# A change to a kernel

A Trainium2 kernel in Tile. Each change is traced through the code before it is run; then its result is given, and at the end why.

## The inputs

From the reference program:

~~~python
D_MODEL = 1024
BATCH = 1
SEQ = 256
DEPTH = 1
N_META = 16
CHUNK = 128
Q_BLOCK = 128
PAD = CHUNK - N_META
D_SSD = 2 * D_MODEL
SSD_HEAD_DIM = 64
H_SSD = D_SSD // SSD_HEAD_DIM
SSD_GROUPS = 4
D_STATE = 128
CONV_K = 4
CONV_DIM = D_SSD + 2 * SSD_GROUPS * D_STATE
H_ATT = 16
ATT_HEAD_DIM = 64
D_ATT = H_ATT * ATT_HEAD_DIM
N_COLS = D_SSD + CONV_DIM + H_SSD + D_ATT + 3 * D_ATT + H_ATT + 2 * D_MODEL
EPS = 1e-6
DEPTH_2 = 2
CONV_CH = 512
N_HEADS = 8
HEAD_DIM = 64
ATTN_CH = N_HEADS * HEAD_DIM
D_MIX = CONV_CH + ATTN_CH
D_IN = 2 * CONV_CH + 3 * ATTN_CH
CONV_K_2 = 31
GRID_W = 64
WIN_R = 8
WIN_C = 16
Q_CB = 16
N_CB = GRID_W // Q_CB
BAND_C = Q_CB + WIN_C
D_FF = 2816
N_EXPERTS = 8
TOP_K = 2
D_FF_EXPERT = 3584
MOE_BLK = 128
N_DENSE = (DEPTH_2 + 1) // 2
N_MOE = DEPTH_2 // 2
D_PLE = 256
LN_EPS = 1e-5
DEEPNORM_ALPHA = (2.0 * DEPTH_2) ** 0.25
DEEPNORM_BETA = (8.0 * DEPTH_2) ** -0.25
_drawn_inputs = setup_inputs
def setup_inputs(seed=0):
    out = dict(first_inputs(seed))
    for name, value in second_inputs(seed + 1).items():
        if name != "x":
            out[name + "_2"] = value
    return out
def setup_inputs(seed=0):
    import zlib
    import numpy as np
    out = dict(_drawn_inputs(seed))
    spreads = {}
    factors = {'b_in_2': 5.729,
     'conv_b_2': 5.953,
     'conv_ln_g_2': 7.331,
     'conv_ln_b_2': 14.11,
     'rpb_2': 64.0,
     'ple_gate_b_2': 25.535,
     'b_out_2': 3.403}
    for name, (base, spread) in spreads.items():
        noise = np.random.default_rng([zlib.crc32(name.encode()), seed]).standard_normal(out[name].shape)
        drawn = base * np.exp(spread * noise) if base else spread * noise
        out[name] = __import__('jax').numpy.asarray(drawn.astype(out[name].dtype))
    for name, factor in factors.items():
        out[name] = (out[name] * factor).astype(out[name].dtype)
    return out
~~~

## The kernel

This version passes the check below. Parts that the changes do not touch are left out, as marked.

~~~python
from contextlib import ExitStack
import numpy as np
import concourse.bass as bass
import concourse.tile as tile
from concourse import mybir
F32 = mybir.dt.float32
F32R = mybir.dt.float32r
BF16 = mybir.dt.bfloat16
I32 = mybir.dt.int32
AF = mybir.ActivationFunctionType
OP = mybir.AluOpType
AX = mybir.AxisListType
PSUM = bass.MemoryType.PSUM
P = 128
D = 1024
NT = 2
KD = 8
META = 16
TALL = META + NT * P
UNIT = 2048
HALVES = 2
RAW3 = 3
CKB = 1
NEG = -1e30
EPS = 1e-6
LN_EPS = 1e-5
ALPHA = 4.0 ** 0.25
FF = 2816
KF = FF // P
NE = 8
FE = 3584
NJ = FE // 512
def _kt(w):
    k, n = w.shape
    return w.reshape(k // P, P, n).transpose(1, 0, 2)
def _flat(a):
    return np.ascontiguousarray(a).reshape(P, -1)
def _cols(w):
    return [_flat(_kt(w[:, c:c + 256])) for c in range(0, w.shape[1], 256)]
def _rows(w, width):
    n = UNIT // width
    out = []
    for c in range(0, w.shape[1], width):
        t = _kt(w[:, c:c + width])
        out += [_flat(t[:, k:k + n]) for k in range(0, t.shape[1], n)]
    return out
O_Z, O_XS, O_B, O_C, O_DT, O_ZA, O_Q, O_K, O_V, O_F, O_G = (
# ... lines 48 to 53 left out
    def xbc(g):
        return (_cols(np.concatenate([w_in[:, O_B + P * g:O_B + P * (g + 1)],
                                      w_in[:, O_C + P * g:O_C + P * (g + 1)]], 1))
                + _cols(w_in[:, O_XS + 512 * g:O_XS + 512 * (g + 1)]))
# ... lines 58 to 69 left out
def _stream_mix(w, wo, pw, pg):
    u = _rows(pw, D)
    for c in range(0, 512, 256):
        u += _cols(w[:, c:c + 256]) + _cols(w[:, 512 + c:768 + c])
    for c in range(0, 512, 256):
        u += _cols(w[:, 1024 + c:1280 + c]) + _cols(w[:, 1536 + c:1792 + c])
    u += _rows(w[:, 2048:], 512)
    o = _rows(wo, 512)
    u += [o[1], o[3], o[0], o[2]]
    u += _rows(pg, 512)
    return u
def _stream_ffn(w1, w3, w2):
    u = []
    for c in range(0, FF, 256):
        u += _cols(w1[:, c:c + 256]) + _cols(w3[:, c:c + 256])
    t = np.concatenate([_kt(w2[:, :512]), _kt(w2[:, 512:])], 1)
    return u + [_flat(t[:, k:k + 4]) for k in range(0, 2 * KF, 4)]
def _stream_moe(w1, w3, w2):
    out = np.empty((NE, 6 * NJ, P, UNIT), np.float32)
    for e in range(NE):
        for j in range(NJ):
            c = slice(512 * j, 512 * j + 512)
            out[e, 6 * j:6 * j + 6] = (_rows(w1[e][:, c], 512) + _rows(w3[e][:, c], 512)
                                       + _rows(w2[e][c], 512))
    return out
def _consts():
    i = np.arange(P)
    ident = np.eye(P)
    tri = (i[:, None] <= i[None, :]) * 1.0
    stri = (i[:, None] < i[None, :]) * 1.0
    caus = np.where(i[None, :] > i[:, None], NEG, 0.0)
    sgn = np.where(i < 32, 1.0, -1.0)[:, None]
    iota = np.tile(i[None, :], (P, 1))
    e = np.arange(8)
    less = np.tile(((e[None, :] < e[:, None]) * 1.0).reshape(1, 64), (P, 1))
    return np.concatenate([ident, tri, stri, caus, sgn, iota, less], 1).astype(np.float32)
_, C_TRI, C_STRI, C_CAUS, C_SGN, C_IOTA, C_LESS = 0, 128, 256, 384, 512, 513, 641
N_CONST = 705
def _rpb_index():
    t = np.arange(256)
    r, c = t // 64, t % 64
    dr = r[None, :] - r[:, None] + 7
    dc = np.clip(c[None, :] - c[:, None] + 15, 0, 30)
    lo = np.clip(c - 8, 0, 48)[:, None]
    outside = (c[None, :] < lo) | (c[None, :] >= lo + 16)
    return dr, np.where(outside, 31, dc)
def _per_part(v):
    return np.ascontiguousarray(v.reshape(-1, P).T)
def _host(i):
# ... lines 119 to 137 left out
    for l in range(2):
        a["ws2"] += _stream_mix(g["w_in_2"][l], g["w_out_2"][l], g["ple_w_2"][l], g["ple_gate_w_2"][l])
        if l == 0:
            a["ws2"] += _stream_ffn(g["ffn_w1_2"][0], g["ffn_w3_2"][0], g["ffn_w2_2"][0])
        a["cols2"].append(np.concatenate(
            [_per_part(g["b_in_2"][l])] + [_per_part(g["conv_w_2"][l][t]) for t in range(31)]
            + [_per_part(g[n][l]) for n in ("conv_b_2", "conv_ln_g_2", "conv_ln_b_2")], 1))
        a["rows2"].append(np.stack([g[n][l] for n in ("b_out_2", "ln1_g_2", "ln1_b_2", "ple_gate_b_2",
                                                     "ln2_g_2", "ln2_b_2")]))
        t = np.pad(g["rpb_2"][l], ((0, 0), (0, 0), (0, 1)), constant_values=NEG)[:, dr, dc].reshape(4, 2, NT, P, NT * P)
        a["rpb"].append(t.transpose(0, 3, 1, 2, 4).reshape(4, P, 1024))
        a["pT"].append(_kt(np.ascontiguousarray(g["p_2"][l, 0].T)))
    a["ws2"], a["cols2"], a["rows2"], a["rpb"], a["pT"] = (
        np.stack(a[n]) for n in ("ws2", "cols2", "rows2", "rpb", "pT"))
# ... lines 152 to 155 left out
R_PRE, R_SSD, R_POST, R_AL = 0, 1024, 3072, 4096
def _steps(order):
    return [(e, order[:i].count(e)) for i, e in enumerate(order)]
def _moe_order(steps):
    out = []
    for i in range(len(steps) + 1):
        if i < len(steps):
            out += [(steps[i][0], 6 * steps[i][1] + t) for t in range(4)]
        if i:
            out += [(steps[i - 1][0], 6 * steps[i - 1][1] + t) for t in (4, 5)]
    return out
STEPS = _steps((0, 0, 0, 4, 0, 4, 0, 4, 0, 4, 0, 4, 4, 4) + (1, 5, 6, 7) * NJ + (2,) * NJ + (3,) * NJ)
WIDE = (1, 2, 3)
FIXED = [e for e, _ in _moe_order(STEPS)].index(4)
class Unit:
    def __init__(self, raw, parts, width):
        self.raw = raw.rearrange("p (k c) -> p k c", c=width)
        self.parts = [[t.rearrange("p (k c) -> p k c", c=width) for t in p] for p in parts]
        self.n = UNIT // width
    def __call__(self, k, c=slice(None)):
        i, k = divmod(k, self.n // len(self.parts))
        return [t[:, k, c] for t in self.parts[i]]
class Kern:
    def __init__(self, tc, ctx, A, nring=(3, 3)):
        self.tc, self.nc, self.A, self.ctx = tc, tc.nc, A, ctx
        nc = self.nc
        self.dram = ctx.enter_context(tc.tile_pool(name="dram", bufs=1, space=bass.MemoryType.DRAM))
        self.const = ctx.enter_context(tc.tile_pool(name="const", bufs=1))
        self.rawp = ctx.enter_context(tc.tile_pool(name="rawp", bufs=nring[0]))
        self.splp = ctx.enter_context(tc.tile_pool(name="splp", bufs=HALVES * nring[1]))
        self.small = ctx.enter_context(tc.tile_pool(name="small", bufs=2))
        self.ps = ctx.enter_context(tc.tile_pool(name="ps", bufs=1, space=PSUM))
        self.hold = ctx.enter_context(ExitStack())
        self.x1 = self.hold.enter_context(tc.tile_pool(name="hold", bufs=1, side="right")).tile([P, NT, D], F32, name="ha")
        self.raws, self.spls = [self.rawp] * nring[0], [self.splp] * (HALVES * nring[1])
        self.ahead, self.ready = 2, []
        self.srcs = [(A["ws"][i],) for i in range(A["ws"].shape[0])]
        self.srcs += [(A["ws2"][i],) for i in range(A["ws2"].shape[0])]
        if "wm" in A:
            self.srcs += [(A["wm"][0, u], e in WIDE) for e, u in _moe_order(STEPS)[:FIXED]]
    def load_ident(self):
        self.cst = self.const.tile([P, N_CONST], F32, name="cst")
        self.nc.scalar.dma_start(self.cst[:, :P], self.A["consts"][:, :P])
        self.ident = self.cst[:, :P]
    def load_consts(self):
# ... lines 201 to 205 left out
        self.ones = self.const.tile([P, P], F32, name="ones")
        nc.gpsimd.memset(self.ones, 1.0)
        self.identb = self.const.tile([P, P], BF16, name="identb")
        nc.vector.tensor_copy(self.identb, self.ident)
        self.nidentb = self.const.tile([P, P], BF16, name="nidentb")
        nc.vector.tensor_scalar(self.nidentb, self.ident, -1.0, None, op0=OP.mult)
        self.causb = self.const.tile([P, P], BF16, name="causb")
# ... lines 213 to 215 left out
    def bank(self, shape, name):
        return self.ps.tile(shape, F32, name=name, bufs=2 if name == "tp" else 3)
    def prepare(self, src, split=True):
        nc = self.nc
        raw = self.next_of(self.raws).tile([P, UNIT], F32, name="raw")
        nc.sync.dma_start(raw, src)
        out, w = [], UNIT // HALVES
        for i in range(HALVES if split else 0):
            splp = self.next_of(self.spls)
            hi = splp.tile([P, w], F32R, name="whi")
            lo = splp.tile([P, w], F32R, name="wlo")
            x = raw[:, w * i:w * i + w]
            nc.scalar.copy(hi, x)
            nc.vector.tensor_sub(lo, x, hi.bitcast(F32))
            out.append((hi, lo))
        return raw, out
    def next_of(self, pools):
        pools.append(pools.pop(0))
        return pools[-1]
    def rows_unit(self, width):
        while self.srcs and len(self.ready) <= self.ahead:
            self.ready.append(self.prepare(*self.srcs.pop(0)))
        return Unit(*self.ready.pop(0), width)
    def cols_unit(self):
        return self.rows_unit(256)
    def mm3(self, out, lhi, llo, rhi, rlo, start, stop):
        nc = self.nc
        nc.tensor.matmul(out, lhi, rhi, start=start, stop=False)
        nc.tensor.matmul(out, lhi, rlo, start=False, stop=False)
        nc.tensor.matmul(out, llo, rhi, start=False, stop=stop)
    def f_out(self, out, w, c, x, t0, t1):
        n = w.n
        for k in range(n):
            self.mm3(out, *w(k, slice(c, c + P)),
                     x[0][:, k, t0:t1], x[1][:, k, t0:t1], k == 0, k == n - 1)
    def t_out(self, outs, w, k0, x, t0, kall):
        n = w.n
        for tb in range(NT):
            for k in range(n):
                kk = k0 + k
                s = slice(t0 + tb * P, t0 + (tb + 1) * P)
                self.mm3(outs[tb], x[0][:, kk, s], x[1][:, kk, s], *w(k),
                         kk == 0, kk == kall - 1)
    def t_jobs(self, jobs, x, t0=0):
        for tb in range(NT):
            s = slice(t0 + tb * P, t0 + (tb + 1) * P)
            for outs, w, ks in jobs:
                for k, kk, start, stop in ks:
                    self.mm3(outs[tb], x[0][:, kk, s], x[1][:, kk, s], *w(k), start, stop)
    def split(self, hi, lo, src):
        self.nc.scalar.copy(hi, src)
        self.nc.vector.tensor_sub(lo, src, hi.bitcast(F32))
    def rstd(self, v, n=P):
        nc = self.nc
        y, t, p = (self.small.tile([P, 2], F32, name="rs_" + c)[:n, :v.shape[1]] for c in "ytp")
        nc.vector.tensor_scalar(y.bitcast(I32), v.bitcast(I32), -0.5, 1597463007.0,
                                op0=OP.mult, op1=OP.add)
        def vyy():
            if v.shape[1] == 1:
                nc.vector.scalar_tensor_tensor(t, y, v, y, op0=OP.mult, op1=OP.mult)
            else:
                nc.vector.tensor_mul(t, y, v)
                nc.vector.tensor_mul(t, t, y)
# ... lines 279 to 286 left out
    def row(self, pool, src, off, n, name, bufs=None, eng=None):
        t = pool.tile([P, n], F32, name=name, bufs=bufs)
        ap = bass.AP(tensor=src.tensor, offset=src.offset + off, ap=[[0, P], [1, n]])
        (eng or self.nc.scalar).dma_start(t, ap)
        return t
    def all_rows(self, src, r0, n, c0, width):
        w = src.shape[1]
        return bass.AP(tensor=src.tensor, offset=src.offset + r0 * w + c0, ap=[[0, P], [w, n], [1, width]])
    def rms_scale(self, x, n, width, scr, eps):
        nc = self.nc
        ss = self.small.tile([P, 1], F32, name="ss")[:n]
        nc.scalar.activation(scr, x, AF.Square, accum_out=ss)
        v = self.small.tile([P, 1], F32, name="ssv")[:n]
        nc.vector.tensor_scalar(v, ss, 1.0 / width, eps, op0=OP.mult, op1=OP.add)
        return self.rstd(v, n)
    def first_block(self):
        tc, nc, A = self.tc, self.nc, self.A
        with ExitStack() as ctx:
            ph = ctx.enter_context(tc.tile_pool(name="b1", bufs=1))
            u = (ph.tile([P, KD, TALL], F32R, name="uhi"), ph.tile([P, KD, TALL], F32R, name="ulo"))
            self.cols1 = ph.tile([P, 137], F32, name="cols1")
            with tc.tile_pool(name="dts", bufs=1, side="right") as rp:
                wdf = rp.tile([P, KD * 48], F32, name="wdf")
                al = rp.tile([P, 64], F32, name="al")
# ... lines 311 to 314 left out
            with tc.tile_pool(name="ssd", bufs=1, side="right") as sp:
                af = self.x1.rearrange("p a b -> p (a b)").rearrange("p (k t) -> p k t", t=NT * P)
                with tc.tile_pool(name="att", bufs=1) as ap:
# ... lines 318 to 322 left out
                yp = ctx.enter_context(tc.tile_pool(name="yT", bufs=1))
                y = (yp.tile([P, 16, NT * P], F32R, name="yhi"), yp.tile([P, 16, NT * P], F32R, name="ylo"))
                p1 = yp.tile([P, KD, NT * P], F32, name="p1")
                self.hgb = yp.tile([P, 16], F32, name="hgb")
# ... lines 327 to 334 left out
            self.rowp = self.hold.enter_context(tc.tile_pool(name="rows", bufs=1, side="right"))
            self.hctx = self.ctx.enter_context(ExitStack())
            self.hp = self.hctx.enter_context(tc.tile_pool(name="hT", bufs=1, side="right"))
            self.ple_load(0)
            with tc.tile_pool(name="mrg", bufs=1, side="right") as mp:
                return self.b1_merge(mp, yp, u, y, af, p1)
    def b1_gate(self, j, half, u, dst):
        w = self.cols_unit()
        for e in range(2):
            m = 8 * half + 2 * j + e
            acc = self.bank([P, NT * P], "acc")
            self.f_out(acc, w, e * P, u, META, TALL)
            self.nc.scalar.activation(dst[e], acc, AF.Tanh, scale=0.5, bias=self.hgb[:, m:m + 1])
    def b1_norm(self, u, others):
        tc, nc, A = self.tc, self.nc, self.A
        with tc.tile_pool(name="nrm", bufs=1, side="right") as pool:
            xs = []
            self.load_ident()
            xm = pool.tile([META, D], F32, name="xm")
            for tb in range(NT):
                x = pool.tile([P, D], F32, name=f"x{tb}")
# ... lines 356 to 363 left out
            for x, n, c0 in xs:
                xn = pool.tile([P, D], F32, name="xn", bufs=3)[:n]
# ... lines 366 to 374 left out
    def b1_dt(self, sc, rp, u, raw, al):
        tc, nc, A = self.tc, self.nc, self.A
        N = 48
        dsk = sc.tile([P, 32], F32, name="dsk")
        nc.vector.tensor_scalar(dsk, al[:, 32:], 0.5, None, op0=OP.mult)
        abc = rp.tile([P, 32], F32, name="abc")
        nc.scalar.activation(abc, al[:, 0:32], AF.Exp)
        nc.vector.tensor_scalar(abc, abc, -1.0, None, op0=OP.mult)
        with tc.tile_pool(name="dt", bufs=1, side="right") as pool:
            hi = pool.tile([P, KD, N], F32R, name="wdfh")
            lo = pool.tile([P, KD, N], F32R, name="wdfl")
# ... lines 386 to 389 left out
            sb = pool.tile([N, 1], F32, name="sb")
            nc.vector.tensor_mul(sb, self.cols1[:N, 0:1], self.sgn[:N])
            t = {n: pool.tile([N, TALL], F32, name="dt_" + n) for n in ("x", "e", "z", "q", "p")}
# ... lines 393 to 407 left out
            spt = rp.tile([P, 3, N], F32, name="spt")
# ... lines 409 to 413 left out
        adt = rp.tile([P, 3, 32], F32, name="adt")
# ... lines 415 to 431 left out
        acs = rp.tile([P, 3, 32], F32, name="acs")
        tot = rp.tile([P, 2, 32], F32, name="tot")
        nck = rp.tile([P, 3, 16], F32, name="nck")
# ... lines 435 to 439 left out
        dd = sc.tile([P, 2, 32], F32, name="dd")
# ... lines 441 to 446 left out
        cdec = sc.tile([P, 32], F32, name="cdec")
        nc.scalar.activation(cdec, tot[:, 1], AF.Exp)
        ea = sc.tile([P, 2, 32], F32, name="ea")
        nc.scalar.activation(ea, acs[:, 1:], AF.Exp)
        nc.vector.tensor_scalar(ea, ea, 0.5, None, op0=OP.mult)
        dth = sc.tile([P, 2, 32], F32, name="dth")
        nc.vector.tensor_scalar(dth, spt[:, 1:, :32], 0.125, None, op0=OP.mult)
        nacs = sc.tile([P, 2, 32], F32, name="nacs")
        nc.vector.tensor_scalar(nacs, acs[:, 1:], -1.0, None, op0=OP.mult)
        self.s = dict(nacs=nacs, dd=dd, cdec=cdec, ea=ea, dth=dth, dsk=dsk)
        nckn = rp.tile([P, 3, 16], F32, name="nckn")
        nc.vector.tensor_scalar(nckn[:M, 0], nck[:M, 0], -1.0, None, op0=OP.mult)
        nc.vector.tensor_scalar(nckn[:, 1:], nck[:, 1:], -1.0, None, op0=OP.mult)
        self.future = sc.tile([P, P], F32, name="future")
        nc.vector.tensor_scalar(self.future, tri, -NEG, NEG, op0=OP.mult, op1=OP.add)
        self.racs = self.dram.tile([32, NT * P], F32, name="racs")
        self.rnck = self.dram.tile([16, TALL], F32, name="rnck")
        for src, dst, n, ck in ((nckn, self.rnck, 16, cks),
# ... lines 465 to 468 left out
            t = rp.tile([32, TALL], F32, name="rows", bufs=2)[:n, :ck[-1][1]]
            nc.vector.tensor_copy(t, tp[:n, :ck[-1][1]])
            nc.scalar.dma_start(dst, t)
    def conv_tile(self, sp, ps, m, out):
        nc, c = self.nc, self.cols1
        w = [c[:, 25 + 24 * t + m:26 + 24 * t + m] for t in range(4)]
        acc = sp.tile([P, TALL], F32, name="cacc", bufs=2)
        nc.scalar.activation(acc, ps, AF.Identity, bias=c[:, 1 + m:2 + m], scale=w[3])
        for d in (1, 2, 3):
            nc.vector.scalar_tensor_tensor(acc[:, d:], ps[:, :TALL - d], w[3 - d], acc[:, d:],
                                           op0=OP.mult, op1=OP.add)
        th = sp.tile([P, TALL], F32, name="cth", bufs=1)
        nc.scalar.activation(th, acc, AF.Tanh, scale=0.5)
        nc.vector.scalar_tensor_tensor(out, th, 1.0, acc, op0=OP.add, op1=OP.mult)
    def b1_xbc(self, sp, g, u):
        nc = self.nc
        cks = ((0, META), (META, META + P), (META + P, TALL))
        bc = sp.tile([P, 2, TALL], F32, name="bc", bufs=2)
# ... lines 487 to 491 left out
        bt = sp.tile([P, 2, P], F32, name="bt", bufs=2)
# ... lines 493 to 498 left out
        for j in range(4):
# ... lines 500 to 503 left out
            x = sp.tile([P, TALL], F32, name="xf", bufs=4)
            self.conv_tile(sp, acc, 4 * g + j, x)
            xf.append(x)
        xt = sp.tile([P, 3, 512], F32, name="xt", bufs=2)
# ... lines 508 to 514 left out
    def b1_z(self, sp, g, u):
        nc = self.nc
        zw = sp.tile([P, NT, 512], F32, name="zw", bufs=2)
        zp = [self.bank([P, 512], "acc") for _ in range(NT)]
        for k0 in (0, 4):
            w = self.rows_unit(512)
            self.t_out(zp, w, k0, u, META, KD)
        for tb in range(NT):
            nc.scalar.activation(zw[:, tb], zp[tb], AF.Tanh, scale=0.5)
            nc.vector.scalar_tensor_tensor(zw[:, tb], zw[:, tb], 1.0, zp[tb], op0=OP.add, op1=OP.mult)
        return zw
    def b1_ssd(self, sp, g, parts, zw, y):
# ... lines 527 to 531 left out
        def hb(t, n=P):
            return t[:n, hs][:, :, None].to_broadcast([n, 8, 64])
        def v8(t):
            return t.rearrange("p (h d) -> p h d", d=64)
        xw = sp.tile([P, 512], F32, name="xw", bufs=1)
        h = [sp.tile([P, 512], F32, name=f"h{c}") for c in range(2)]
# ... lines 538 to 541 left out
        xw = sp.tile([P, 512], F32, name="xw", bufs=1)
# ... lines 543 to 547 left out
        for c in (1, 2):
# ... lines 549 to 551 left out
            seg = sp.tile([P, 8, P], F32, name="seg", bufs=3)
# ... lines 553 to 557 left out
            xd = sp.tile([P, 512], F32, name="xd", bufs=2)
# ... lines 559 to 565 left out
            yt = sp.tile([P, 512], F32, name="yt", bufs=2)
            t1 = sp.tile([P, 512], F32, name="xw", bufs=1)
            t2 = sp.tile([P, 512], F32, name="xw", bufs=1)
# ... lines 569 to 580 left out
    def b1_qkv(self, ap, g, u):
        nc = self.nc
        cks = ((0, META), (META, META + P), (META + P, TALL))
        q = ap.tile([P, 2, 2, NT * P], F32, name="q", bufs=2)
        nc.gpsimd.memset(q[64:, :, 0], 0.0)
        nc.gpsimd.memset(q[:64, :, 1], 0.0)
        k = ap.tile([P, 2, TALL], F32, name="k", bufs=2)
        v = ap.tile([P, 2, TALL], F32, name="v", bufs=1)
        vt = ap.tile([P, 3, 256], F32, name="vt", bufs=2)
        z = ap.tile([P, 2, NT * P], F32, name="z", bufs=2)
# ... lines 591 to 614 left out
    def b1_att(self, ap, g, q, k, vt, z, a):
        nc = self.nc
        last = None
        for hd in range(5):
            if hd < 4:
                new = self.b1_logits(ap, g, hd, q, k)
            if last:
# ... lines 622 to 632 left out
                pt = ap.tile([P, 3, P], F32, name="pt", bufs=2)
                pm = ap.tile([META, NT, P], F32, name="pm", bufs=2)
# ... lines 635 to 643 left out
    def b1_logits(self, ap, g, hd, q, k):
        nc = self.nc
        m, e = divmod(hd, 2)
        if hd == 0:
            self.ck = ap.tile([P, 4, TALL], F32, name="ck", bufs=CKB)
# ... lines 649 to 651 left out
        for tb in range(NT):
# ... lines 653 to 656 left out
            L = ap.tile([P, TALL], F32, name="L", bufs=4)[:, :n]
            mx = self.small.tile([P, 1], F32, name="mx", bufs=4)
            nc.vector.tensor_tensor_reduce(out=L, in0=sp, in1=ck[:, :n], scale=1.0, scalar=3e38,
                                           op0=OP.add, op1=OP.min, accum_out=mx)
            sm = self.small.tile([P, 1], F32, name="smx", bufs=4)
# ... lines 662 to 666 left out
    def b1_merge(self, mp, yp, u, y, af, p1):
        tc, nc, A = self.tc, self.nc, self.A
        T = NT * P
        a = self.transposed()
        self.split(a[0], a[1], af)
        mhi = mp.tile([P, KD, T], F32R, name="mhi")
        mlo = mp.tile([P, KD, T], F32R, name="mlo")
# ... lines 674 to 678 left out
        for j in range(4):
            ga = [mp.tile([P, T], F32, name="ga", bufs=4) for _ in range(2)]
# ... lines 681 to 691 left out
        outs = [[self.ps.tile([P, 512], F32, name="sm" if c * tb else "acc", bufs=3) for tb in range(NT)]
                for c in range(2)]
        gp = self.row(yp, A["rows1"], R_POST, D, "ylo", eng=nc.sync)
        xr = yp.tile([P, NT, D], F32, name="p1")
        for tb in range(NT):
            nc.sync.dma_start(xr[:, tb], A["x"][tb])
        ss = mp.tile([P, NT, 2], F32, name="ss2")
        scr = mp.tile([P, 512], BF16, name="scr")
        for some in ([(0, 0)], [(0, 4), (1, 0), (1, 4)]):
# ... lines 701 to 709 left out
        with tc.high_priority():
            for tb in range(NT):
                v = self.small.tile([P, 1], F32, name="ssv")
# ... lines 713 to 722 left out
    def layer_norm(self, x, out, g, b, n=D, eps=LN_EPS):
        nc = self.nc
        k = n // 512
        st = self.small.tile([P, 2, 6], F32, name="lnst")
        for j in range(k):
            nc.vector.bn_stats(st[:, j], x[:, 512 * j:512 * j + 512])
        mv = self.small.tile([P, 2], F32, name="lnmv")
        nc.vector.bn_aggr(mv, st[:, :k].rearrange("p a b -> p (a b)"))
        v = self.small.tile([P, 1], F32, name="lnv")
# ... lines 732 to 740 left out
    def to_f(self, h, tb, hT):
        for q in range(2):
            tp = self.bank([P, 4, P], "tp")
            for k in range(4):
                self.nc.tensor.transpose(tp[:, k], h[:, (4 * q + k) * P:(4 * q + k + 1) * P], self.ident)
            s = slice(tb * P, tb * P + P)
            self.split(hT[0][:, 4 * q:4 * q + 4, s], hT[1][:, 4 * q:4 * q + 4, s], tp)
    def rowk(self, src, off, name="row"):
        return self.row(self.rowp, src, off, D, "row", bufs=2)
    def second_block(self, hT, out):
        tc, nc = self.tc, self.nc
        keep = self.ctx.enter_context(tc.tile_pool(name="keep2", bufs=1))
        h, other = self.x1, keep.tile([P, NT, D], F32, name="hb")
        wr = keep.tile([P, KD * (NE + 2)], F32, name="wr")
        nc.scalar.dma_start(wr, self.A["wr"])
        self.gb = wr[:, KD * NE:]
        self.wr = tuple(keep.tile([P, KD, NE], F32R, name=n) for n in ("wrh", "wrl"))
# ... lines 758 to 767 left out
    def ple_load(self, l):
        T = NT * P
        pT = self.hp.tile([P, 2, T], F32, name="pT")
        self.nc.scalar.dma_start(pT, self.A["pT"][l])
        self.p = self.hp.tile([P, 2, T], F32R, name="phi"), self.hp.tile([P, 2, T], F32R, name="plo")
        self.split(*self.p, pT)
    def ple_prod(self, l):
        phi, plo = self.p
        self.pw = self.hp.tile([P, NT, D], F32, name="pw")
# ... lines 777 to 790 left out
    def transposed(self):
        return tuple(self.hp.tile([P, KD, NT * P], F32R, name=n) for n in ("hhi", "hlo"))
    def mix(self, l, h, hT, h1):
        tc, nc, A = self.tc, self.nc, self.A
        T = NT * P
        self.ple_prod(l)
        with ExitStack() as ctx:
            mp = ctx.enter_context(tc.tile_pool(name="mix", bufs=1, side="right"))
            cl = mp.tile([P, 156], F32, name="cols2")
            nc.scalar.dma_start(cl, A["cols2"][l])
            rows = [self.rowk(A["rows2"], (6 * l + j) * D) for j in range(3)]
            hb = mp.tile([P, 8], F32, name="hb")
            nc.vector.tensor_scalar(hb[:, :4], cl[:, 4:8], 0.5, None, op0=OP.mult)
            nc.vector.tensor_scalar(hb[:, 4:], cl[:, 8:12], 0.125, None, op0=OP.mult)
            u = mp.tile([P, 4, T + 30], F32, name="u")
            nc.gpsimd.memset(u[:, :, :15], 0.0)
            nc.gpsimd.memset(u[:, :, T + 15:], 0.0)
            cv = mp.tile([P, 4, T], F32, name="cv")
            for j in range(2):
                wa = self.cols_unit()
                wg = self.cols_unit()
                for e in range(2):
# ... lines 813 to 815 left out
                    a = mp.tile([P, T], F32, name="a", bufs=2)
# ... lines 817 to 819 left out
                    t = mp.tile([P, T], F32, name="gt", bufs=2)
                    nc.scalar.activation(t, pg, AF.Tanh, scale=0.5, bias=hb[:, m:m + 1])
                    nc.vector.scalar_tensor_tensor(u[:, m, 15:15 + T], t, 1.0, a, op0=OP.add, op1=OP.mult)
            q = mp.tile([P, 4, 2, T], F32, name="q")
            nc.gpsimd.memset(q[64:, :, 0], 0.0)
            nc.gpsimd.memset(q[:64, :, 1], 0.0)
            k = mp.tile([P, 4, T], F32, name="k")
            Ls = []
            def logits(hd):
                Ls.append(self.nb_logits(mp, hd, q, k, A["rpb"][l]))
# ... lines 830 to 846 left out
            v = mp.tile([P, NT, 512], F32, name="v")
# ... lines 848 to 853 left out
            cat = (mp.tile([P, KD, T], F32R, name="cathi"), mp.tile([P, KD, T], F32R, name="catlo"))
# ... lines 855 to 871 left out
            cn = mp.tile([P, NT, 512], F32, name="cn")
# ... lines 873 to 877 left out
            for m in range(4):
# ... lines 879 to 881 left out
                s = mp.tile([P, T], F32, name="cs", bufs=2)
                t = mp.tile([P, T], F32, name="ct", bufs=2)
# ... lines 884 to 889 left out
            outs = [[self.ps.tile([P, 512], F32, name="sm" if c * tb else "acc", bufs=3) for tb in range(NT)]
# ... lines 891 to 903 left out
    def nb_logits(self, mp, hd, q, k, rpb):
        nc = self.nc
        T = NT * P
        m, e = divmod(hd, 2)
        if e == 0:
            self.rb = mp.tile([P, 2, NT, T], F32, name="rb", bufs=2)
            nc.scalar.dma_start(self.rb.rearrange("p a b c -> p (a b c)"), rpb[m])
        out = []
        for tb in range(NT):
            sp = self.bank([P, T], "acc")
            nc.tensor.matmul(sp, q[:, m, e, tb * P:tb * P + P], k[:, m], start=True, stop=True)
            L = mp.tile([P, T], F32, name="L", bufs=6)
            mx = self.small.tile([P, 1], F32, name="mx", bufs=4)
# ... lines 917 to 919 left out
            sm = self.small.tile([P, 1], F32, name="smx", bufs=4)
# ... lines 921 to 925 left out
    def nb_out(self, mp, hd, L, v, cl, cat):
        nc = self.nc
        T = NT * P
# ... lines 929 to 936 left out
        pt = mp.tile([P, 2, T], F32, name="pt", bufs=2)
# ... lines 938 to 945 left out
    def ple(self, h, hT, r, pb):
        nc, A = self.nc, self.A
        with self.tc.tile_pool(name="ple", bufs=2, side="right") as pool:
            for c in range(2):
# ... lines 950 to 953 left out
                for tb in range(NT):
                    t = pool.tile([P, 512], F32, name="pg")
# ... lines 956 to 960 left out
    def dense(self, l, h, hT, h2):
        tc, nc, A = self.tc, self.nc, self.A
        T = NT * P
        with ExitStack() as ctx:
            fp = ctx.enter_context(tc.tile_pool(name="ffn", bufs=1, side="right"))
# ... lines 966 to 970 left out
            ghi = fp.tile([P, KF, T], F32R, name="ghi")
            glo = fp.tile([P, KF, T], F32R, name="glo")
            for j in range(FF // 256):
                w1 = self.cols_unit()
                w3 = self.cols_unit()
                for e in range(2):
# ... lines 977 to 979 left out
                    s = fp.tile([P, T], F32, name="s", bufs=3)
# ... lines 981 to 985 left out
            outs = [[self.ps.tile([P, 512], F32, name="sm" if c * tb else "acc", bufs=3) for tb in range(NT)]
# ... lines 987 to 1004 left out
    def moe(self, l, h, hT, out):
        tc, nc, A = self.tc, self.nc, self.A
        mm = nc.tensor.matmul
        with ExitStack() as ctx:
            raw2 = ctx.enter_context(tc.tile_pool(name="raw2", bufs=2))
            mp = ctx.enter_context(tc.tile_pool(name="moe", bufs=1))
            self.gat = ctx.enter_context(tc.tile_pool(name="gat", bufs=1))
            self.xgs, self.xns, self.ohs = [], [self.gat] * 2, [self.gat] * 2
            rctx = ctx.enter_context(ExitStack())
            raw3 = rctx.enter_context(tc.tile_pool(name="raw3", bufs=RAW3))
            self.raws = [raw2] * 2 + [raw3] * RAW3 + self.raws
            rctx2 = ctx.enter_context(ExitStack())
            rt = rctx2.enter_context(tc.tile_pool(name="rt", bufs=1))
            wrh, wrl = self.wr
            thi = mp.tile([P, NT, D], F32R, name="thi")
            tlo = mp.tile([P, NT, D], F32R, name="tlo")
            with tc.high_priority():
# ... lines 1022 to 1026 left out
                lt = rt.tile([NE, NT * P], F32, name="lt")
# ... lines 1028 to 1031 left out
                lg = rt.tile([P, NT, NE], F32, name="lg")
                nc.vector.tensor_copy(lg, lq)
                sel = rt.tile([P, NT, NE], F32, name="sel")
                for tb in range(NT):
                    gt = rt.tile([P, NE, NE], F32, name="gt", bufs=2)
                    eq = rt.tile([P, NE, NE], F32, name="eq", bufs=2)
# ... lines 1038 to 1051 left out
                pos = rt.tile([P, NT, NE], F32, name="pos")
                nc.vector.scalar_tensor_tensor(pos, pp[:, :2], 1.0, sel, op0=OP.add, op1=OP.mult)
                nc.vector.tensor_scalar(pos, pos, -1.0, None, op0=OP.add)
                mx = rt.tile([P, NT], F32, name="rmx")
                gs = rt.tile([P, NT], F32, name="rsum")
                gate = rt.tile([P, NT, NE], F32, name="gate")
# ... lines 1058 to 1064 left out
                cnt = rt.tile([P, NE], F32, name="cnt")
# ... lines 1066 to 1069 left out
            gt = rt.tile([P, NE, NE], F32, name="gt", bufs=2)
            eq = rt.tile([P, NE, NE], F32, name="eq", bufs=2)
            key = rt.tile([P, NE], F32, name="key")
# ... lines 1073 to 1076 left out
            rank = rt.tile([P, NE], F32, name="rank")
            nc.vector.tensor_reduce(rank, gt, axis=AX.X, op=OP.add)
            perm = rt.tile([P, NE, NE], F32, name="perm")
            nc.vector.tensor_tensor(perm, rank[:, None, :].to_broadcast([P, NE, NE]),
                                    iota[:, :, None].to_broadcast([P, NE, NE]), op=OP.is_equal)
            def choose(dst, src, ind, n):
                nc.vector.tensor_mul(eq[:, :n], ind, src[:, None, :].to_broadcast([P, n, NE]))
                nc.vector.tensor_reduce(dst, eq[:, :n], axis=AX.X, op=OP.add)
            whof = rt.tile([P, NE + 5], F32, name="whof")
            choose(whof[:, :NE], iota, perm, NE)
            caps = rt.tile([P, NE + 1], F32, name="caps")
# ... lines 1088 to 1091 left out
            ovf = rt.tile([P, NE + 1], F32, name="ovf")
# ... lines 1093 to 1096 left out
            order = rt.tile([P, NE + 1], F32, name="order")
            choose(order[:, :NE], ovf[:, :NE], self.less, NE)
            nc.vector.tensor_reduce(order[:, NE:], ovf[:, :NE], axis=AX.X, op=OP.add)
            ind = rt.tile([P, 4, NE + 1], F32, name="ind")
            for i in range(4):
                nc.vector.scalar_tensor_tensor(ind[:, i], order, float(i), ovf, op0=OP.is_equal, op1=OP.mult)
            def overflowing(dst, src):
                some = rt.tile([P, NE + 1], F32, name="some", bufs=2)
                nc.vector.tensor_copy(some[:, :NE], src)
                nc.vector.tensor_copy(some[:, NE:], src[:, 0:1])
                if dst[1] is not None:
                    nc.vector.tensor_sub(some, some, dst[1])
                each = rt.tile([P, 4, NE + 1], F32, name="each", bufs=2)
                nc.vector.tensor_mul(each, ind, some[:, None, :].to_broadcast([P, 4, NE + 1]))
                nc.vector.tensor_reduce(dst[0], each, axis=AX.X, op=OP.add)
            overflowing((whof[:, NE:NE + 4], None), whof[:, :NE])
            who = mp.tile([P, NE + 5], I32, name="who")
            nc.vector.tensor_copy(who, whof)
            posp = mp.tile([P, NT, NE + 5], F32, name="posp")
            gatep = mp.tile([P, NT, NE + 5], F32, name="gatep")
# ... lines 1117 to 1130 left out
            raw4 = ctx.enter_context(tc.tile_pool(name="raw4", bufs=1, side="right"))
            self.raws = [raw4] + self.raws
            self.ahead = 3
            self.mp = ctx.enter_context(tc.tile_pool(name="exp", bufs=1, side="right"))
            self.xgs, self.xns, self.ohs = [], [self.gat] * 2, [self.gat] * 2
            def narrow():
                self.raws = [p for p in self.raws if p is not raw3]
            def widen():
                rctx.close()
                more = ctx.enter_context(tc.tile_pool(name="more", bufs=1, side="right"))
                self.xgs = [more] * 4
                self.xns = [more] * 3 + self.xns
                self.ohs = [more] * 4 + self.ohs
                self.ya = more
            es = [nc.sync.value_load(who[0:1, i:i + 1], min_val=0, max_val=NE - 1) for i in range(1, NE)]
            self.srcs += [(A["wm"][0, u] if e == 0 else self.wsrc(es[e - 1], u), e in WIDE)
                          for e, u in _moe_order(STEPS)[FIXED:]]
            a, b = P, P // 2
            fin, stats, gb = [], [], []
            def rows():
                for i in range(2):
                    t = self.ya.tile([P, D], F32, name=f"y{5 + i}")
                    for c in range(2):
                        acc = self.bank([P, 4, P], "acc")
                        for k in range(4):
                            at = KD * i + 4 * c + k
                            mm(acc[:, k], self.gb[:, at:at + 1].to_broadcast([P, P]), self.ident, start=True, stop=True)
                        nc.scalar.copy(t[:, 512 * c:512 * c + 512], acc.rearrange("p a b -> p (a b)"))
                    gb.append(t)
                fin.extend(self.ya.tile([P, D], F32, name=n) for n in ("y7", "y8"))
                stats.append(self.mp.tile([P, NT, 2, 6], F32, name="stats"))
            def done(sums):
                self.last_norm(r, sums, fin, stats[0], *gb, out)
            self.passes(posp, gatep, STEPS, r, first, [
                {4: [(4, b)]}, {1: [(1, a), (NE, b)], 5: [(5, b)]},
                {6: [(6, b)], 7: [(7, b)]}, {2: [(2, a)]}, {3: [(3, a)]}], (NE, 4, 5, 6, 7), {2: narrow, 3: widen, len(STEPS) - NJ: rows}, done)
            n = nc.values_load(who[0:1, NE + 4:], min_val=0, max_val=4)
            with ExitStack() as some:
                for i in range(4):
                    some.enter_context(tc.If(n > i))
                    e = nc.sync.value_load(who[0:1, NE + i:NE + i + 1], min_val=0, max_val=NE - 1)
                    steps = _steps((0,) * NJ)
                    self.srcs, self.ready = [(self.wsrc(e, u),) for _, u in _moe_order(steps)], []
                    self.passes(posp, gatep, steps, r, {}, [{0: [(NE + 1 + i, a)]}], done=done)
    def last_norm(self, x, sums, out, st, g, b, dst):
        nc = self.nc
        cc = [slice(512 * i, 512 * i + 512) for i in range(2)]
        xs = []
        for c in range(2):
            xs.append(next(sums))
            for tb in range(NT):
                nc.vector.bn_stats(st[:, tb, c], xs[c][tb])
        mv = self.small.tile([P, NT, 2], F32, name="mv2", bufs=1)
        for tb in range(NT):
            nc.vector.bn_aggr(mv[:, tb], st[:, tb].rearrange("p a b -> p (a b)"))
        v = self.small.tile([P, NT], F32, name="lnv2", bufs=1)
        nc.vector.tensor_scalar(v, mv[:, :, 1], LN_EPS, None, op0=OP.add)
        r = self.rstd(v)
        for tb in range(NT):
            mu, rr = mv[:, tb, 0:1], r[:, tb:tb + 1]
            if tb == 0:
                o = out[tb][:, 768:]
                m = self.small.tile([P, 1], F32, name="lnm")
                nc.vector.scalar_tensor_tensor(m, mu, -1.0, rr, op0=OP.mult, op1=OP.mult)
                nc.scalar.activation(o, xs[1][tb][:, 256:], AF.Identity, scale=rr, bias=m)
                nc.vector.tensor_mul(o, o, g[:, 768:])
                nc.vector.tensor_add(o, o, b[:, 768:])
            for c in range(2):
                n = 512 - 256 * (c > tb)
                s = slice(512 * c, 512 * c + n)
                o = out[tb][:, s]
                nc.vector.scalar_tensor_tensor(o, xs[c][tb][:, :n], mu, g[:, s], op0=OP.subtract, op1=OP.mult)
                nc.vector.scalar_tensor_tensor(o, o, rr, b[:, s], op0=OP.mult, op1=OP.add)
                nc.sync.dma_start(dst[tb][:, cc[c]], out[tb][:, cc[c]])
        for tb in range(NT):
            nc.scalar.copy(x[:, tb, cc[1]], xs[1][tb])
    def wsrc(self, e, u):
        return self.A["wm"][bass.ds(e, 1), u].rearrange("a p c -> (a p) c")
    def one_hot(self, pos, group):
        oh = self.gat.tile([P, NT, 2 * P], F32R, name="oh")
        at = 0
        for e, n in sum(group.values(), []):
            for tb in range(NT):
                self.nc.vector.tensor_scalar(oh[:, tb, at:at + n], self.iota[:, :n], pos[:, tb, e:e + 1], None,
                                             op0=OP.is_equal)
            at += n
        return oh
    def gather(self, gate, group, oh):
        nc = self.nc
        mm = nc.tensor.matmul
        blocks = sum(group.values(), [])
        starts = [sum(n for _, n in blocks[:i]) for i in range(len(blocks) + 1)]
        width = starts[-1]
        gsl = self.gat.tile([P, 3], F32, name="gsl", bufs=2)
        xs = [tuple(self.turn_of(self.xgs, [P, KD, P], "xg") for _ in range(2)) if n == P else
              (self.turn_of(self.xns, [P, KD, 64], "xn", F32),) for _, n in blocks]
        for k in range(0, KD, 2):
            for i, src in enumerate(self.t):
                acc = self.bank([P, 2, 2 * P], "acc")
                for q in range(2):
# ... lines 1231 to 1233 left out
                for (_, n), at, x in zip(blocks, starts, xs):
                    src, dst = acc[:, :, at:at + n], x[i if n == P else 0][:, k:k + 2]
                    if n == P or i == 0:
                        nc.scalar.copy(dst, src)
                    else:
                        nc.vector.tensor_add(dst, dst, src)
        gp = self.bank([P, 3], "sm")
        out = []
        for i, ((e, n), at, x) in enumerate(zip(blocks, starts, xs)):
            tp = self.bank([P, NT, P], "tp")
            for tb in range(NT):
# ... lines 1245 to 1249 left out
            nc.scalar.copy(ohT, tp)
            out.append((e, x, ohT, gsl[:, i:i + 1]))
        nc.vector.tensor_copy(gsl[:, :len(blocks)], gp[:, :len(blocks)])
        return {e: [out.pop(0) for _ in b] for e, b in group.items()}
    def turn_of(self, pools, shape, name, dtype=F32R):
        pool = self.next_of(pools)
        return pool.tile(shape, dtype, name=name, bufs=pools.count(pool))
    def passes(self, pos, gate, steps, r, got, groups, aside=(), events={}, done=None):
        todo, left, ys = None, None, {}
        groups = list(groups)
        for i, step in enumerate(steps + [None]):
            new = None
            if i in events:
                events[i]()
            for e, _ in steps[i:i + (3 if i > 5 else 1)]:
                if e not in got:
                    got.update(self.gather(gate, groups[0], self.one_hot(pos, groups.pop(0))))
            if step:
                e, j = step
                new = (e, j, self.hidden([b[1] for b in got[e]]))
            if left:
                self.scatter(left, r)
                left = None
            if not step:
                break
            if todo:
                e, j, gs = todo
                if j == 0:
                    ys[e] = [self.ya.tile([P, D], F32, name=f"y{7 if b[0] == 4 else b[0]}") if b[0] in aside else
                             [self.bank([P, 512], "sm") for _ in range(2)] for b in got[e]]
                    ys[e] = [[y[:, :512], y[:, 512:]] if b[0] in aside else y for y, b in zip(ys[e], got[e])]
                self.down(ys[e], gs, j, [b[0] in aside for b in got[e]])
                if j == NJ - 1:
                    left = self.scaled(ys[e], got[e])
            todo = new
        done(self.last_sums(r, todo, ys, got, aside))
    def last_sums(self, r, todo, ys, got, aside):
        nc = self.nc
        e, j, gs = todo
        here = [b[0] in aside for b in got[e]]
        cc = [slice(512 * i, 512 * i + 512) for i in range(2)]
        def scatter(c, parts):
            for tb in range(NT):
                for i, (_, ohT, t) in enumerate(parts):
                    nc.tensor.matmul(outs[tb], ohT[:, tb], t, start=c == 0 and i == 0, stop=i == len(parts) - 1)
                if c == 0:
                    nc.vector.tensor_add(r[:, tb, cc[0]], r[:, tb, cc[0]], outs[tb])
        self.down(ys[e], gs, j, here, (0,))
        outs = [self.bank([P, 512], "acc") for _ in range(NT)]
        parts = self.scaled(ys[e], got[e], (0,))
        self.down(ys[e], gs, j, here, (1,), {1: lambda: scatter(0, parts)})
        yield [r[:, tb, cc[0]] for tb in range(NT)]
        outs = [self.bank([P, 512], n) for n in ("acc", "sm")]
        for tb in range(NT):
            nc.tensor.matmul(outs[tb], self.ident, r[:, tb, cc[1]], start=True, stop=False)
        with self.tc.high_priority():
            parts = self.scaled(ys[e], got[e], (1,))
            scatter(1, parts)
        yield outs
    def hidden(self, xs):
        nc, mp = self.nc, self.mp
        hs = [[], []]
        for i in range(2):
# ... lines 1313 to 1318 left out
            for x, acc in zip(xs, accs):
                if len(x) == 1 or i == 0:
                    t = mp.tile([P, 512], F32, name="eg", bufs=3)
                    nc.scalar.activation(t, acc, AF.Copy if len(x) == 1 else AF.Silu)
                    acc = t
                hs[i].append(acc)
        out = []
        for x, s, t in zip(xs, *hs):
            if len(x) == 2:
                gh = mp.tile([P, 4, P], F32R, name="egs", bufs=4)
# ... lines 1329 to 1332 left out
                gl = mp.tile([P, 4, P], F32R, name="egs", bufs=4)
                self.split(gh, gl, tp)
                out.append((gh, gl))
            else:
                sums = []
                for a in (s, t):
# ... lines 1339 to 1341 left out
                    g = mp.tile([P, 4, 64], F32, name="gd" if not sums else "gt", bufs=2 if sums else 4)
                    nc.vector.tensor_reduce(g, tp.rearrange("p k (h s) -> p k s h", h=2), axis=AX.X, op=OP.add)
                    sums.append(g)
                g = sums[0]
                nc.scalar.activation(g, g, AF.Silu)
                nc.vector.tensor_mul(g, g, sums[1])
                out.append((g,))
        return out
    def pair(self, out, x, kx, w, k, first, last, n):
        if len(x) == 2:
            self.mm3(out, x[0][:, kx], x[1][:, kx], *w(k), first and k == 0, last and k == n - 1)
        else:
            h = 64 * (k % 2)
            self.nc.tensor.matmul(out[h:h + 64], x[0][:, kx], w.raw[:, k], start=first and k < 2,
                                  stop=last and k >= n - 2)
    def down(self, ys, gs, j, aside, halves=(0, 1), between={}):
        nc = self.nc
        outs = [[self.ps.tile([P, 512], F32, name=n, bufs=3) for n in ("acc", "sm")] if a else y
                for y, a in zip(ys, aside)]
        for c in halves:
            w = self.rows_unit(512)
            for y, g, a in zip(outs, gs, aside):
                for k in range(4):
                    self.pair(y[c], g, k, w, k, a or j == 0, a or j == NJ - 1, 4)
                    if k in between:
                        between[k]()
            for y, o, a in zip(ys, outs, aside):
                if not a:
                    continue
                if j == 0:
                    nc.scalar.copy(y[c], o[c])
                else:
                    nc.vector.tensor_add(y[c], y[c], o[c])
    def scaled(self, ys, blocks, halves=(0, 1)):
        nc, mp = self.nc, self.mp
        out = []
        for c in halves:
            for y, (_, _, ohT, gate) in zip(ys, blocks):
                yh = mp.tile([P, 512], F32R, name="yh", bufs=2)
                yl = mp.tile([P, 512], F32R, name="yl", bufs=2)
                nc.scalar.activation(yh, y[c], AF.Copy, scale=gate)
                nc.vector.scalar_tensor_tensor(yl, y[c], gate, yh.bitcast(F32), op0=OP.mult, op1=OP.subtract)
                out += [(c, ohT, yh), (c, ohT, yl)]
        return out
    def scatter(self, parts, r):
        nc = self.nc
        for c in range(2):
            some = [p for p in parts if p[0] == c]
            for tb in range(NT):
                acc = self.bank([P, 512], "acc")
                for i, (_, ohT, t) in enumerate(some):
                    nc.tensor.matmul(acc, ohT[:, tb], t, start=i == 0, stop=i == len(some) - 1)
                cc = slice(512 * c, 512 * c + 512)
                nc.vector.tensor_add(r[:, tb, cc], r[:, tb, cc], acc)
def _program(tc, A, out):
    with ExitStack() as ctx:
        k = Kern(tc, ctx, A)
        k.second_block(k.first_block(), out)
def kernel(**inputs):
    import concourse.bacc as bacc
    from concourse.bass_utils import run_bass_kernel_spmd
    arrays = {k: np.ascontiguousarray(v) for k, v in _host(inputs).items()}
    nc = bacc.Bacc("TRN2", target_bir_lowering=False, num_devices=1)
    aps = {k: nc.dram_tensor(f"in_{k}", v.shape, mybir.dt.from_np(v.dtype), kind="ExternalInput").ap()
           for k, v in arrays.items()}
    out = nc.dram_tensor("out_0", (NT, P, D), F32, kind="ExternalOutput").ap()
    with tile.TileContext(nc) as tc:
        _program(tc, aps, out)
    r = run_bass_kernel_spmd(nc, [{f"in_{k}": v for k, v in arrays.items()}], core_ids=[0])
    return np.asarray(r.results[0]["out_0"]).reshape(1, NT * P, D)
~~~

## The check

Each version is built for the chip and then run in the instruction-level simulator with its race detector on. The run must end, and the outputs must be finite and agree with the reference within bounds. A version can fail by a data race, a semaphore race, a deadlock, NaN or inf, wrong values, a read of memory that it has not written, or a refusal by the build. The simulator fills memory that was never written with NaN and refuses most reads of bytes that still belong to an earlier tile. Tile gives a tile its slot at its first write; tiles of one tag take their slots in the order in which the code first writes them, while other ready work may be reordered; a deadlock over slots is found when the kernel is built. The race detector takes semaphore waits and drains, with what follows from them, as order. Queue order serves between TensorE's matmuls and transposes, except in the row-tile case below; on another engine it does not order a compute instruction's write after an earlier compute instruction's read, whatever the distance. It also counts as data races, when nothing orders them, two engines on one PSUM bank and 32-partition quadrant, reads included; two matmuls from different row tiles of one tiling mode into one bank and quadrant; and two Pool instructions in which different Q7 cores both read or both write the same 16 partitions, the cores being counted from each operand's start partition. A wait on an engine's compute instruction covers its earlier compute instructions. Most reads of SBUF or PSUM bytes last written under another tensor's name are refused, padding included.

## Change 1, to the kernel above

~~~diff
--- before.py
+++ after.py
@@ -164,9 +164,20 @@
         if i:
             out += [(steps[i - 1][0], 6 * steps[i - 1][1] + t) for t in (4, 5)]
     return out
-STEPS = _steps((0, 0, 0, 4, 0, 4, 0, 4, 0, 4, 0, 4, 4, 4) + (1, 5, 6, 7) * NJ + (2,) * NJ + (3,) * NJ)
+def _mixed():
+    small = [e for e in (0, 4, 5, 6, 7) for _ in range(NJ)]
+    out = [small.pop(0) for _ in range(4)]
+    for _ in range(NJ):
+        for e in (1, None, None, None, 2, None):
+            out.append(small.pop(0) if e is None else e)
+    for i in range(NJ):
+        out.append(3)
+        if i % 2 == 0 and small:
+            out.append(small.pop(0))
+    return _steps(out)
+STEPS = _mixed()
 WIDE = (1, 2, 3)
-FIXED = [e for e, _ in _moe_order(STEPS)].index(4)
+FIXED = next(i for i, (e, _) in enumerate(_moe_order(STEPS)) if e)
 class Unit:
     def __init__(self, raw, parts, width):
         self.raw = raw.rearrange("p (k c) -> p k c", c=width)
@@ -1139,7 +1150,7 @@
                 rctx.close()
                 more = ctx.enter_context(tc.tile_pool(name="more", bufs=1, side="right"))
                 self.xgs = [more] * 4
-                self.xns = [more] * 3 + self.xns
+                self.xns = [more] * 2 + self.xns
                 self.ohs = [more] * 4 + self.ohs
                 self.ya = more
             es = [nc.sync.value_load(who[0:1, i:i + 1], min_val=0, max_val=NE - 1) for i in range(1, NE)]
@@ -1157,13 +1168,14 @@
                             mm(acc[:, k], self.gb[:, at:at + 1].to_broadcast([P, P]), self.ident, start=True, stop=True)
                         nc.scalar.copy(t[:, 512 * c:512 * c + 512], acc.rearrange("p a b -> p (a b)"))
                     gb.append(t)
-                fin.extend(self.ya.tile([P, D], F32, name=n) for n in ("y7", "y8"))
                 stats.append(self.mp.tile([P, NT, 2, 6], F32, name="stats"))
             def done(sums):
+                if not fin:
+                    fin.extend(self.ya.tile([P, D], F32, name=n) for n in ("y7", "y8"))
                 self.last_norm(r, sums, fin, stats[0], *gb, out)
             self.passes(posp, gatep, STEPS, r, first, [
-                {4: [(4, b)]}, {1: [(1, a), (NE, b)], 5: [(5, b)]},
-                {6: [(6, b)], 7: [(7, b)]}, {2: [(2, a)]}, {3: [(3, a)]}], (NE, 4, 5, 6, 7), {2: narrow, 3: widen, len(STEPS) - NJ: rows}, done)
+                {4: [(4, b)], 1: [(1, a), (NE, b)]}, {2: [(2, a)], 5: [(5, b)]},
+                {6: [(6, b)], 7: [(7, b)]}, {3: [(3, a)]}], (NE, 1, 2, 4, 5, 6, 7), {2: narrow, 3: widen, len(STEPS) - 6: rows}, done)
             n = nc.values_load(who[0:1, NE + 4:], min_val=0, max_val=4)
             with ExitStack() as some:
                 for i in range(4):
@@ -1221,7 +1233,7 @@
         blocks = sum(group.values(), [])
         starts = [sum(n for _, n in blocks[:i]) for i in range(len(blocks) + 1)]
         width = starts[-1]
-        gsl = self.gat.tile([P, 3], F32, name="gsl", bufs=2)
+        gsl = self.gat.tile([P, 3], F32, name="gsl", bufs=5)
         xs = [tuple(self.turn_of(self.xgs, [P, KD, P], "xg") for _ in range(2)) if n == P else
               (self.turn_of(self.xns, [P, KD, 64], "xn", F32),) for _, n in blocks]
         for k in range(0, KD, 2):
@@ -1275,7 +1287,7 @@
             if todo:
                 e, j, gs = todo
                 if j == 0:
-                    ys[e] = [self.ya.tile([P, D], F32, name=f"y{7 if b[0] == 4 else b[0]}") if b[0] in aside else
+                    ys[e] = [self.ya.tile([P, D], F32, name="y" + ".96.5757"[b[0]] if b[0] < NE else "y8") if b[0] in aside else
                              [self.bank([P, 512], "sm") for _ in range(2)] for b in got[e]]
                     ys[e] = [[y[:, :512], y[:, 512:]] if b[0] in aside else y for y, b in zip(ys[e], got[e])]
                 self.down(ys[e], gs, j, [b[0] in aside for b in got[e]])
~~~

### Trace

1. Hunks in order.
 - `_mixed()` replaces the STEPS literal; FIXED becomes the index of the first unit whose expert is nonzero. Touches weight stream order, gather times and lifetimes.
 - `widen`: `self.xns = [more] * 2 + ...`, so tag xn has one slot less in `more`.
 - `rows`: the y7/y8 `fin` tiles move into `done`, under `if not fin`.
 - `passes` call: four groups; aside gains 1 and 2; `rows` fires at `len(STEPS) - 6`.
 - `gather`: gsl bufs 2 to 5.
 - `passes`: y names come from ".96.5757"; tag y9 is new in `more`.

2. Step list. `small` holds 35 entries: 0, 4, 5, 6, 7, seven each. Four zeros take indices 0-3. The rounds are: 4-9 = 1,0,0,0,2,4; 10-15 = 1,4,4,4,2,4; 16-21 = 1,4,4,5,2,5; 22-27 = 1,5,5,5,2,5; 28-33 = 1,5,6,6,2,6; 34-39 = 1,6,6,6,2,6; 40-45 = 1,7,7,7,2,7. The tail 46-55 is 3,7,3,7,3,7,3,3,3,3. That is 56 steps, seven per expert, and `_steps` numbers j from 0 to 6 for each.

3. Does the weight stream still match consumption? `_moe_order` emits four units of step i, then two of step i-1; `passes` runs `hidden` (four) and then `down` of `todo` (two). FIXED: four units at i=0 and six each at i=1..3 give 22; entry 22 is (1, 0). The first 22 are all expert 0, taken from `A["wm"][0, u]`, as `__init__` writes them. `[FIXED:]` continues with `self.wsrc(es[e - 1], u)` for the nonzero experts and `A["wm"][0, u]` for expert 0, appended before `passes`. No unit is lost or doubled.

4. When does each gather run? `steps[i:i + (3 if i > 5 else 1)]`. i=4 meets 1: group {4, 1+NE}, after `widen` at i=3. i=6 sees index 8 = 2: group {2, 5}. i=28 sees index 30 = 6: group {6, 7}. i=44 sees 46 = 3: group {3}. Expert 4 (index 9) and 5 (index 19) are already in `got`. Widths are 64+128+64=256, 192, 128 and 128, within the oh tile's 2P columns. At most three blocks go into gsl's three columns. The dict return pops blocks in group order, matching `blocks`.

5. Do four xn slots suffice for narrow blocks 4, NE, 5, 6, 7? The rotation is more, more, gat, gat, more. Expert 0 is not in WIDE, so its units have no split parts and its x is narrow; `ys[0]` takes two sm banks per block out of three, so it has one block, presumably one gat slot. Block 5 is written at i=6 while 0 still runs (last hidden at i=7), so it uses the other gat slot. Block 6 at i=28 finds 0's slot free. Block 7 at i=28 needs a `more` slot; block 4's last hidden was index 17. The release precedes the new first write in code, so no cycle arises.

6. xg has four slots and each wide block takes two. Blocks 1 and 2 fill them at i=4 and i=6. Block 3 at i=44 reuses 1's pair, last read at hidden index 40. The ohT allocation lines are left out; if they use `turn_of(self.ohs, ...)`, blocks 4, 1, NE, 2 take `more`, 5 and 6 take gat, 7 and 3 take `more`. 4 is scattered at i=19, before 28; 1 and NE at i=42, before 44. 0 is scattered at i=9, before 6 needs gat. Each reuse follows a release.

7. gsl: `first` plus four groups make five tiles for five slots, so even the gates of expert 1, read at i=41, are never in the way. The overflow passes come later, when all are done.

8. PSUM sm is the tightest place. `ys[0]` holds two of three sm banks from i=1 until `scaled` at i=8. At i=5 expert 1 now has two aside blocks, and `[self.ps.tile(...) for n in ("acc", "sm")]` names two sm tiles. Is that four of three? A slot is given at first write. In `for c in halves`, c=1 writes only the sm tiles: block 1's matmuls, then NE's, then the evacuations. `nc.scalar.copy(y[c], o[c])` for block 1 (later `tensor_add`) depends only on block 1's matmuls, so it can be scheduled ahead of NE's first matmul and frees the third bank. NE's matmul waits on ScalarE or VectorE, which waits on an earlier PE instruction only. No cycle. At j=0 the copy target y9 has never been used before.

9. Other sm users: `gp` in gather at i=4 and i=6 takes the third bank and is drained by the gsl copy. With 1 and 2 aside, nobody holds sm from i=9 to i=46. `ys[3]` takes two at i=47; 7's downs at i=48, 50 and 52 use the third one block at a time. `last_sums` takes one sm and acc banks after that. The `hidden` bank lines are left out; the passing order already ran `hidden` of expert 1's two blocks with two sm banks held.

10. Aside accumulation for wide blocks: `a or j == 0` makes every step start and stop its own group, so y9 and y6 receive a copy at j=0 and adds at j=1..6. `pair` takes the two-part branch, `w(k)` exists because 1 and 2 are in WIDE, and outputs span 128 partitions. `scaled` then reads SBUF y and SBUF yh, both from partition 0: legal on VectorE.

11. y names: 1→y9, 2→y6, 4→y5, 5→y7, 6→y5, 7→y7, NE→y8. Single slots. y5: 4 is read last at i=18, 6 writes at i=31 and ends at i=40, and `rows` writes gb at i=50. y6: 2 ends at i=45, gb at i=50. y7: 5 ends at i=30, 7 runs i=42 to 52, `fin` is written in `last_norm`. y8: NE ends at i=41. Had `fin` stayed in `rows`, its first write would still come in `last_norm`; moving it changes only the call's place. `fin` is made before `next(sums)` is consumed but written after, and stays for the overflow passes.

12. `narrow` at i=2 and `widen` at i=3: both steps are still expert 0, so six units pass between them exactly as before, and raw3's last units are consumed. `self.ya` is set at i=3, before the first aside y at i=5.

13. yh/yl have two slots and expert 1 makes four parts; the c=0 parts are freed by `scatter` of c=0, which needs nothing from c=1. The two-block case has the same dependencies as before, except that y is SBUF. r adds run in program order on VectorE with Tile's own dependencies; 7's scatter at i=53 precedes `last_sums`.

14. Space: `more` loses 2,048 bytes of xn and gains 4,096 of y9, net +2,048; gsl grows by three small slots. Totals over left-out pools cannot be formed, so a small refusal risk remains.

15. Weighing: the riskiest new access is the second aside sm tile at i=5 beside expert 0's two held banks, closed by the per-block evacuation `nc.scalar.copy(y[c], o[c])`, which needs only the first block. Every slot reused in steps 5, 6 and 11 is freed earlier in code order. Remaining doubts are the SBUF total and the left-out bank use. The forecast is a pass.

Verdict before the run: it passes the check (chance of passing: 77 in 100).

### Result

The version passed the check. It also gave the right result on a Trainium2 chip.

## Why change 1 passed

A near version deadlocked:

~~~text
DeadlockException: Deadlock detected!
Tile gsl_13529 (needed by I-13611, InstTensorCopy from kernel.py::1264) is waiting for a slot of tag 'gsl' (without tag= or offset=, a tile's tag is its name) of pool 'gat' (bufs=2); all of that tag's slots are held by gsl_10910, gsl_11251.
Tile raw_15127 (needed by I-15128, InstDMACopy from kernel.py::232) is waiting for a slot of tag 'raw' (without tag= or offset=, a tile's tag is its name) of pool 'rawp' (bufs=3); all of that tag's slots are held by raw_14980, raw_15112, raw_15118.
If the tiles on a line above must be live at the same time, raise bufs= for their tag or give some of them another tag.
[cut]
~~~

From that version to this one:

~~~diff
--- before.py
+++ after.py
@@ -1234,5 +1234,5 @@
         starts = [sum(n for _, n in blocks[:i]) for i in range(len(blocks) + 1)]
         width = starts[-1]
-        gsl = self.gat.tile([P, 3], F32, name="gsl", bufs=2)
+        gsl = self.gat.tile([P, 3], F32, name="gsl", bufs=5)
         xs = [tuple(self.turn_of(self.xgs, [P, KD, P], "xg") for _ in range(2)) if n == P else
               (self.turn_of(self.xns, [P, KD, 64], "xn", F32),) for _, n in blocks]
~~~

`gather` takes one gsl tile per call, and its gates stay in use until `scaled` has read them for every block of the group. The new order keeps experts 1 and 2 live for long: their last steps are indices 40 and 44, so their gates are read at i=41 and i=45. Their groups are gathered at i=4 and i=6; group {6, 7} follows at i=28.

With `bufs=2` the near version's message shows gsl_13529, needed by an InstTensorCopy, with both slots held by gsl_10910 and gsl_11251. The pattern fits those three groups; the assignment is likely, since the message names no group. Deferring the copy does not help. Expert 6 ends at index 39, so `scaled` reads its gate at i=40 and writes `yh` there, before expert 1's `yh` at i=41. Tiles of one tag are first written in code order, so expert 1 waits for expert 6's gate, which waits for expert 1's slot. The waiting raw tile is likely the weight ring backing up behind this.

`bufs=5` gives each of the five tiles, `first` plus four groups, its own slot. The deciding rule is that slot rule together with the code's order. In the old order group {6, 7} was gathered at i=14, and its gsl copy could wait: expert 0's gates had been read at i=11, and `scaled` read expert 4's later in iteration 14, before any gate of group {6, 7} was needed.

The trace in hindsight. Step 7 decided it: five gsl tiles, five slots. Step 15 instead called the sm banks riskiest.

False:
- Step 2, "3,7,3,7,3,7,3,3,3,3": the tail is 3,7,3,3,7,3,3,7,3,3.
- Step 5, "last hidden was index 17": expert 4's last is 18.
- Step 6, "4 is scattered at i=19": i=20.
- Step 9, "48, 50 and 52": 48, 51 and 54.
- Step 11, "4 is read last at i=18": `scaled` reads at i=19; "i=42 to 52": to 54.
- Step 13, "7's scatter at i=53": i=55, still before `last_sums`.

The corrected times keep each reuse after its release. The result settles step 14's space doubt. Steps 6 (ohT slots) and 9 (`hidden` banks) rested on left-out lines.

To carry over. When steps are interleaved so that some groups live much longer, count for each gathered tag, the smallest included, how many groups are live at once, and compare that with its `bufs`, because tiles of one tag are first written in code order.
